# A change to a kernel

A Trainium2 kernel in raw Bass. Each change is traced through the code before it is run; then its result is given, and at the end why.

## The inputs

From the reference program:

~~~python
D_MODEL = 2048
BATCH = 1
SEQ = 256
DEPTH = 1
HEAD_DIM = 128
GRID_W = 64
Q_BLOCK = 128
A_Q_HEADS = 8
A_KV_HEADS = 2
A_GROUP = A_Q_HEADS // A_KV_HEADS
B_HEADS = 8
WIN_ROWS_MAX = 8
WIN_COLS = 16
A_WIDTH = A_Q_HEADS * HEAD_DIM
B_WIDTH = B_HEADS * HEAD_DIM
MIX_WIDTH = A_WIDTH + B_WIDTH
A_KV_WIDTH = A_KV_HEADS * HEAD_DIM
IN_WIDTH = A_WIDTH + 2 * A_KV_WIDTH + 3 * B_WIDTH
D_FF = 4 * D_MODEL
PLE_DIM = 256
ROPE_THETA = 10000.0
ROPE_AXIS_DIM = HEAD_DIM // 2
NORM_EPS = 1e-6
CTX_LEN = 256
D_CONV = D_MODEL // 2
CONV_WIDTH = 31
CONV_PAD = (CONV_WIDTH - 1) // 2
D_HGRN = D_MODEL // 2
HGRN_HEAD_DIM = 128
HGRN_HEADS = D_HGRN // HGRN_HEAD_DIM
HGRN_CHUNK = 64
D_FF_2 = 4 * D_MODEL
N_MOD = 6
EPS = 1e-6
D_IN = 5 * D_HGRN + 2 * D_CONV + 2 * D_MODEL
_drawn_inputs = setup_inputs
def setup_inputs(seed=0):
    out = dict(first_inputs(seed))
    for name, value in second_inputs(seed + 1).items():
        if name != "x":
            out[name + "_2"] = value
    return out
def setup_inputs(seed=0):
    import zlib
    import numpy as np
    out = dict(_drawn_inputs(seed))
    spreads = {}
    factors = {'q_norm': 3.73,
     'k_norm': 3.203,
     'pre_ple_norm': 5.635,
     'ctx_2': 8.0,
     'c_ctx_2': 8.0,
     'b_mod_2': 3.637,
     'norm_pre_mix_2': 5.952,
     'norm_post_mix_2': 7.9,
     'norm_pre_mlp_2': 6.643,
     'norm_post_mlp_2': 7.849,
     'conv_dw_b_2': 64.0,
     'conv_ln_g_2': 64.0,
     'conv_ln_b_2': 200.0,
     'hgrn_lb_logits_2': 8.0,
     'hgrn_norm_g_2': 8.0}
    for name, (base, spread) in spreads.items():
        noise = np.random.default_rng([zlib.crc32(name.encode()), seed]).standard_normal(out[name].shape)
        drawn = base * np.exp(spread * noise) if base else spread * noise
        out[name] = __import__('jax').numpy.asarray(drawn.astype(out[name].dtype))
    for name, factor in factors.items():
        out[name] = (out[name] * factor).astype(out[name].dtype)
    return out
~~~

## The kernel

This version passes the check below. Parts that the changes do not touch are left out, as marked.

~~~python
from contextlib import ExitStack
import numpy as np
import concourse.bass as bass
from concourse import mybir
ALU = mybir.AluOpType
ACT = mybir.ActivationFunctionType
F32 = mybir.dt.float32
F32R = mybir.dt.float32r
I8 = mybir.dt.int8
AX_X = mybir.AxisListType.X
P = 128
T = 256
TH = T // P
# ... lines 14 to 17 left out
GRID = 64
ROWS = T // GRID
# ... lines 20 to 23 left out
RPB_R, RPB_C = 15, 31
WIN = 16
EPS = 1e-6
SCALE = float(HD) ** -0.5
# ... lines 28 to 43 left out
_n = 0
for _g in VEC_GROUPS:
    for _name, _rows in _g:
        COL[_name] = _n
# ... lines 48 to 54 stand in the diff
NORMS = ["norm0", "norm1", "norm2"] + MODS
POSTS = ["post0", "post1", "post2", "post3", "post4"]
ROOTS = ["norm0", "post0", "norm1", "normc", "post1", "norm2", "post2", "norm3", "post3", "norm4", "post4"]
RMS = {k: n for n, k in enumerate(ROOTS)}
WHOLE = {k: n for n, k in enumerate(("norm0", "norm1", "normc", "post1", "norm2"))}
def shape_constants():
    t = np.arange(T)
    n = HD // 4
    freq = (np.float32(10000.0) ** (-np.arange(n, dtype=np.float32) / np.float32(n))).astype(np.float32)
    ar = (t // GRID).astype(np.float32)[:, None] * freq[None]
    ac = (t % GRID).astype(np.float32)[:, None] * freq[None]
    cos = np.concatenate([np.cos(ar), np.cos(ar), np.cos(ac), np.cos(ac)], 1)
    sin = np.concatenate([-np.sin(ar), np.sin(ar), -np.sin(ac), np.sin(ac)], 1)
    rope = np.stack([cos, sin]).astype(np.float32)
    rope = rope.reshape(2, TH, P, HD).transpose(2, 0, 1, 3).reshape(P, -1)
    c = np.arange(P) % GRID
    c0 = np.clip(c - WIN // 2, 0, GRID - WIN)
    kc = np.arange(GRID)
    inside = (kc[None] >= c0[:, None]) & (kc[None] < c0[:, None] + WIN)
    colmask = np.where(inside, 0.0, FAR).astype(np.float32)
    ident = np.eye(P, dtype=np.float32)
    small = np.concatenate([ident, np.ones((P, P), np.float32)], 1)
    j = np.arange(P)[:, None]
    q = np.arange(P)[None]
    split = []
    for m in LEVELS:
        first = np.array([b + i for b in range(0, P, 2 * m) for i in range(m)])
        mid = q // (2 * m) * (2 * m) + m
# ... lines 83 to 97 stand in the diff
        masks.append((s // (2 * m) == tt // (2 * m)) & ((s % (2 * m) < m) != (tt % (2 * m) < m)))
    masks.append(s == tt)
    sums = np.concatenate([x.astype(np.float32) for x in sums], 1)
    masks = np.concatenate([x.astype(np.float32) for x in masks], 1)
    early = np.concatenate([rope, colmask], 1)
    return {"k_small": small, "k_early": np.ascontiguousarray(early),
            "k_sums": np.ascontiguousarray(sums), "k_masks": np.ascontiguousarray(masks)}
def build(nc, I, out):
    ctx = ExitStack()
    with ctx:
        base = nc.sbuf_base + (-nc.sbuf_base) % 64
        limit = nc.sbuf_usable_end
        cursor = [base]
        def at(name, shape, dt, offset):
            size = int(np.prod(shape[1:])) * (1 if dt == I8 else 4)
            assert offset + size <= limit, (name, offset + size, limit)
            return nc.alloc_sbuf_tensor_at(name, shape, dt, offset=offset)
        def sb(name, shape, dt):
            size = int(np.prod(shape[1:])) * (1 if dt == I8 else 4)
            t = at(name, shape, dt, cursor[0])
            cursor[0] += size + (-size) % 32
# ... lines 119 to 121 left out
        K = 1024
        raw = sb("raw", [P, NSLOT, 2, NCH], F32)
        whi_at = cursor[0]
        whi = sb("whi", [P, NSLOT, 2, NCH], F32R)
        wlo_at = cursor[0]
        wlo = sb("wlo", [P, NSLOT, 2, NCH], F32R)
        xhi_at = cursor[0]
        xhi = sb("xhi", [P, KT, T], F32R)
        xlo_at = cursor[0]
        xlo = sb("xlo", [P, KT, T], F32R)
        hhi_at = cursor[0]
        hhi = sb("hhi", [P, KT, T], F32R)
        hlo_at = cursor[0]
        hlo = sb("hlo", [P, KT, T], F32R)
        res_at = cursor[0]
# ... lines 137 to 139 left out
        ones = small[:, P:2 * P]
        cols = sb("cols", [P, NCOL], F32)
        mcol = sb("mcol", [P, 5, KT], F32)
        modT = sb("modT", [P, NMOD * KT, 2], F32)
# ... lines 144 to 149 stand in the diff
        stat = sb("stat", [P, 160], F32)
        ngain_at = cursor[0]
        ngain = sb("ngain", [P, NCH], F32)
        work_at = cursor[0]
# ... lines 154 to 156 left out
        xs = at("xs", [P, TH, D], F32, work_at + 16 * K)
        yrow = at("yrow", [P, TH, D], F32, work_at)
        gbc = at("gbc", [P, D], F32, work_at + 32 * K)
        rrow = at("rrow", [P, TH, NCH], F32, work_at + 32 * K)
        sqrow = at("sqrow", [P, TH, NCH], F32, work_at + 36 * K)
        erow = at("erow", [P, TH, D], F32, work_at + 16 * K)
        trow = at("trow", [P, TH, D], F32, work_at + 16 * K)
        tjunk = at("tjunk", [P, D], F32, work_at + 32 * K)
# ... lines 165 to 167 left out
        gbc4 = at("gbc4", [P, D], F32, work_at + 16 * K)
        ojunk = at("ojunk", [P, TH, NCH], F32, work_at + 24 * K)
        sig = at("sig", [P, TH, NCH], F32, tcol_at)
        rjunk = at("rjunk", [P, TH, NCH], F32, work_at + 44 * K)
        crow = at("crow", [P, TH, D], F32, xhi_at)
        hrow = at("hrow", [P, TH, D], F32, xlo_at)
        prow = at("prow", [P, TH, PLE], F32, work_at + 56 * K)
        vecs = at("vecs", [P, len(VEC_GROUPS), P], F32, work_at + 52 * K)
        xjunk = [at("xjunk0", [P, D], F32, work_at + 4 * K), at("xjunk1", [P, D], F32, work_at + 22 * K)]
        MSLOT = 4
        mraw = at("mraw", [P, MSLOT, 2, NCH], F32, work_at + 40 * K)
# ... lines 179 to 182 left out
        bm = at("bm", [P, TH, B_H, T], F32, work_at + 36 * K)
        NB = B_H * RPB_R * RPB_C
        bias_rows = nc.dram_tensor("bias_rows", (GRID, NB), F32, kind="Internal").ap()
        qkT = at("qkT", [P, 26, T], F32, hhi_at)
        prob = at("prob", [P, 2, TH, T], F32, hhi_at + 26 * K)
        probT = [at("probT0", [P, TH, T], F32, hhi_at + 30 * K), at("probT1", [P, TH, T], F32, work_at + 52 * K)]
        gqk = at("gqk", [P, NA * HD], F32, hhi_at)
        rota = at("rota", [P, 2, SET * HD], F32, hhi_at + 8 * K)
        cv = at("cv", [P, TH, DH], F32, work_at + 32 * K)
        cf = at("cf", [P, 2, TH, DH], F32, work_at)
        lfc = [at("lfc0", [P, TH, DH], F32, work_at + 40 * K), at("lfc1", [P, TH, DH], F32, work_at + 16 * K)]
        S0 = at("S0", [P, 2, DH], F32, work_at + 40 * K)
        lb = at("lb", [P, 2, DH], F32, work_at + 48 * K)
        lt = at("lt", [P, 2, DH], F32, work_at + 40 * K)
        le = at("le", [P, 2, DH], F32, hhi_at + 8 * K)
        mask_rows = at("mask_rows", [P, len(LEVELS) + 1, P], F32, xhi_at)
# ... lines 199 to 202 left out
        cgrow = at("cgrow", [P, 2, TH, NCH], F32, res_at + 8 * K)
        uT = at("uT", [P, HH, T], F32, work_at + 48 * K)
        yT = at("yT", [P, HH, T], F32, res_at + 8 * K)
        ysq = at("ysq", [P, HH, T], F32, res_at)
        uhi = at("uhi", [P, HH, T], F32R, res_at)
        ulo = at("ulo", [P, HH, T], F32R, res_at + 8 * K)
        lnm = at("lnm", [P, T], F32, work_at + 56 * K)
        GW = NCH
        LF = [at("lf0", [P, 2, TH, GW], F32, work_at + 48 * K), at("lf1", [P, 2, TH, GW], F32, hhi_at)]
        LFR = [at("lf0r", [P, 2, TH, GW], F32R, work_at + 48 * K), at("lf1r", [P, 2, TH, GW], F32R, hhi_at)]
        qT = [at("qT0", [P, 2, T], F32, work_at + 56 * K), at("qT1", [P, 2, T], F32, hhi_at + 8 * K)]
        kT = [at("kT0", [P, 2, 2, T], F32, tcol_at), at("kT1", [P, 2, 2, T], F32, hhi_at + 10 * K)]
        qinit = at("qinit", [P, 2, 2, P], F32, hhi_at + 14 * K)
        qfar = at("qfar", [P, 2, 2, P], F32, ngain_at)
        sc = at("sc", [P, 2, 2, TH, P], F32, hlo_at)
# ... lines 218 to 224 stand in the diff
            a, b = max(0, -dd), max(0, dd)
            off = dd if of_input else 0
            if ct < HH // 2:
                return x.rearrange("p (r c) -> p r c", c=GRID)[:, :, a + off:GRID - b + off]
            return x[:, (a + off) * GRID:T + (off - b) * GRID]
# ... lines 230 to 243 stand in the diff
        TB = [4, 5]
        MB = 6
        landed = [sem(f"landed{i}") for i in range(NSLOT)]
        hi_done = sem("hi_done")
        lo_done = sem("lo_done")
        pe_done = sem("pe_done")
# ... lines 250 to 320 left out
        kt_done = sem("kt_done")
# ... lines 322 to 324 left out
        d_done = sem("d_done")
        qk_done = sem("qk_done")
# ... lines 327 to 362 left out
        S = {}
# ... lines 364 to 384 left out
        plan = {}
# ... lines 386 to 400 left out
        stage("pw", 4, 4)
# ... lines 402 to 410 left out
        for name, kinds, c0, per in MOD_PLAN:
            where = [8 * (c0 + j) + u for j, count in enumerate(per) for u in AT[count]]
            assert len(where) == 8 * len(kinds)
            for m, kind in enumerate(kinds):
                both = kind == "b"
                n = n_both if both else n_one
                n_both, n_one = n_both + both, n_one + (not both)
                for r in range(8):
                    a = where[8 * m + r]
                    MOD_AT.setdefault((name, a // 8), {})[a % 8] = len(MODQ)
                    MODQ.append((n, r, n_sum, 2 if both else 1, n_ops))
# ... lines 422 to 433 left out
        def merge(*extras):
            out = {}
            for e in extras:
                for u, f in e.items():
                    out.setdefault(u, []).append(f)
# ... lines 439 to 449 left out
        def slots(table, first, n=8):
            return {s - first: f for s, f in table.items() if first <= s < first + n}
# ... lines 452 to 465 left out
        def _(sp):
# ... lines 467 to 469 left out
            def vector_loads():
                for gi, group in enumerate(VEC_GROUPS):
                    r = 0
                    for name, rows in group if gi else ():
                        if name == "conv_dw_w_2a":
                            src = I["conv_dw_w_2"][0].rearrange("a (b p) -> (a b) p", p=P)[0:128]
                        elif name == "conv_dw_w_2b":
                            src = I["conv_dw_w_2"][0].rearrange("a (b p) -> (a b) p", p=P)[128:248]
                        elif name == "c_ctx_2":
                            src = I[name].rearrange("(b p) -> b p", p=P)
                        else:
                            src = I[name][0].rearrange("(b p) -> b p", p=P)
                        sp.dma_start(vecs[r:r + rows, gi, :], src).then_inc(vec_in, 16)
                        r += rows
            def bias_rows_out():
                sp.dma_start(bias_rows, bass.AP(I["rel_pos_bias"].tensor, 0, [[0, GRID], [1, NB]])).then_inc(bias_copied, 16)
            def head_gains():
                sp.dma_start(gqk[:, 0:A_Q * HD].rearrange("p (h d) -> p h d", d=HD),
                             bass.AP(I["q_norm"].tensor, 0, [[0, P], [0, A_Q], [1, HD]])).then_inc(gqk_in, 16)
                sp.dma_start(gqk[:, A_Q * HD:].rearrange("p (h d) -> p h d", d=HD),
                             bass.AP(I["k_norm"].tensor, 0, [[0, P], [0, A_KV], [1, HD]])).then_inc(gqk_in, 16)
            def tables():
                sp.dma_start(early[:], I["k_early"]).then_inc(early_in, 16)
            def load(src, p, s):
                if not (isinstance(p, int) and p < NSLOT):
                    sp.wait_ge(lo_done, p - (NSLOT - 1))
                sp.dma_start(raw[:, s % NSLOT], src).then_inc(landed[s % NSLOT], 16)
            def chunk(w, p, col, n=8, s=0, extra=()):
                for u in range(n):
                    load(w[:, u, :, bass.ds(col, NCH)], p + u, s + u)
                    if u in extra:
                        extra[u]()
            def bias_load(n):
                r, h = n // B_H, n % B_H
                src = bass.AP(bias_rows.tensor, h * RPB_R * RPB_C + (7 - r) * RPB_C + 15,
                              [[NB - 1, GRID], [RPB_C, ROWS], [1, GRID]])
                dst = bm[GRID * (r % 2):GRID * (r % 2) + GRID, r // 2, h].rearrange("p (a b) -> p a b", a=ROWS)
                sp.dma_start(dst, src).then_inc(bias_in, 16)
# ... lines 508 to 568 left out
        def _(act):
            def split(p, s):
                if isinstance(p, int) and p >= n_pieces:
                    return
                act.wait_ge(landed[s % NSLOT], (p - s % NSLOT) * 4 + 16)
                if not (isinstance(p, int) and p < NSLOT):
                    act.wait_ge(pe_done, p - (NSLOT - 1))
                nc.scalar.activation(whi[:, s % NSLOT], raw[:, s % NSLOT], ACT.Copy).then_inc(hi_done, 1)
            def chunk(p, evac=None, n=8, s=0, extra=(), held=0):
                for u in range(n):
                    if u in extra:
                        extra[u]()
                    if u < n - held:
                        split(p + (3 + u), s + 3 + u)
                if evac:
                    act.wait_ge(pe_done, p + n)
                    evac()
# ... lines 586 to 612 left out
            def c_exps():
                act.wait_ge(vec_cols, 2)
                nc.scalar.activation(stat[:, 64:96], cols[:, COL["c_2"]:COL["c_2"] + 32], ACT.Exp, scale=-1.0).then_inc(c_exp, 1)
# ... lines 616 to 635 left out
            act.wait_ge(pe_done, plan["o"][0])
# ... lines 637 to 642 left out
            def softmax_exp(i):
                act.wait_ge(mx_done, i + 1)
                for th in range(TH):
                    if i < B_H:
                        src, sc = prob[:, i % 2, th], 1.0
                    else:
                        src, sc = ps[:, i % 2, th * T:(th + 1) * T], SCALE
# ... lines 650 to 704 left out
            def mlp(k, u0, scale, extras):
                p0, g0 = plan[k]
                t0 = TG[k][0]
                for i in range(NSB):
                    for j, (kind, c) in enumerate(SEQ):
# ... lines 710 to 724 left out
                        evac = relu if kind == "U" else evac_to(yrow, c * NCH, g) if i == 0 else None
# ... lines 726 to 740 left out
            def mod_high(k, g, dst):
                act.wait_ge(t_free, TG[k][0] + g + 1)
                nc.scalar.activation(dst[:, 2 * g:2 * g + 2], tcol[:, g % 2], ACT.Copy).then_inc(t_hi, 1)
# ... lines 744 to 750 left out
            def lower_bound_in():
                act.wait_ge(m_mul, n_mlp1_ops)
                for n, t in enumerate((lb, lt)):
                    act.dma_start(t[:], bass.AP(I["hgrn_lb_logits_2"].tensor, n * DH, [[0, P], [2 * DH, 2], [1, DH]])).then_inc(lg_in, 16)
            def embedding_in():
# ... lines 756 to 758 left out
                act.dma_start(sums[:].rearrange("p a b -> p (a b)"), I["k_sums"]).then_inc(sums_in, 16)
            def post1_gain():
                act.wait_ge(pe_done, plan["ctx"][0])
# ... lines 762 to 767 left out
            def lb_exps():
                act.wait_ge(lb_diff, 3)
                nc.scalar.activation(le[:], lb[:], ACT.Exp)
                nc.scalar.activation(lt[:], lt[:], ACT.Exp).then_inc(lb_exp, 1)
# ... lines 772 to 774 left out
            def lb_softmax():
                act.wait_ge(lb_log, 1)
                nc.scalar.activation(lb[:], lb[:], ACT.Exp).then_inc(lb_soft, 1)
# ... lines 778 to 784 left out
            def ctx_decay(n):
                act.wait_ge(cs_done, n + 1)
                nc.scalar.activation(lfc[n // 2][:, :, n % 2 * NCH:(n % 2 + 1) * NCH], ps[:, TB[0]:TB[0] + 2], ACT.Exp).then_inc(cs_exp, 1)
# ... lines 788 to 800 left out
            for c in range(5):
                evac = evac_to(cv, c * NCH, ctx_group(c)) if c < 2 else \
                    evac_to(cf[:, (c - 2) // 2], c % 2 * NCH, ctx_group(c), ACT.Exp, -1.0)
                chunk(p0 + 8 * c, evac, extra=slots(ctx_slots, 8 * c))
# ... lines 805 to 837 left out
            for c in range(4):
                chunk(p0 + 8 * c, lambda c=c: gate_out(c, g0 + c), extra=slots(gate_slots, 8 * c))
            chunk(plan["ctxb"][0], evac_to(cf[:, 1], NCH, ctx_group(5), ACT.Exp, -1.0),
                  extra={1: lambda: post2_squares(3), 3: lambda: norm3_squares(0), 4: lambda: norm3_squares(1), 5: lambda: norm3_squares(2),
                         6: lambda: norm3_squares(3), 7: norm3_scale})
            def mask_rows_in():
                act.wait_ge(pe_done, plan["x2"][0])
# ... lines 845 to 849 left out
            def sig_only(dst, col, g):
                def f():
                    for th in range(TH):
                        ins = nc.scalar.activation(dst[:, th, col:col + NCH], ps[:, bank(g) + th], ACT.Sigmoid)
                    ins.then_inc(sig_done, 1)
                return f
            def half_evac(dst, c, g, func=ACT.Copy):
                def f():
                    for th in range(TH):
                        ins = nc.scalar.activation(dst[:, c % 2, th], ps[:, bank(g) + th], func)
# ... lines 860 to 865 left out
            def cast_sums():
                act.wait_ge(cs_done, 4)
                nc.scalar.activation(sums_r[:], sums[:], ACT.Copy).then_inc(sums_cast, 1)
# ... lines 869 to 876 left out
            def forget_out(col_, c, g):
                def f():
                    if c == 2:
                        act.wait_ge(cs_dec, 4)
                    evac_to(rows5[:, RF + (c - 2) // 2], col_, g, ACT.Exp, -1.0)()
                return f
            for c in range(14):
# ... lines 884 to 886 left out
                elif c < 6:
                    f = forget_out(col_, c, g)
                elif c < 10:
                    f = sig_only(rows5[:, RQ + (c - 6) // 2], col_, g)
                elif c < 12:
# ... lines 892 to 896 left out
                chunk(p0 + 8 * c, f, extra=slots(x2_slots, 8 * c))
# ... lines 898 to 921 left out
            def log_forget(hg):
                if hg:
                    act.wait_ge(pe_done, plan["pw"][0])
# ... lines 925 to 928 left out
            def turned_rows(pair, j):
# ... lines 930 to 933 left out
                if pair >= 2:
                    act.wait_ge(qk_done, (pair - 1) * N_S)
                    act.wait_ge(s_done, (pair - 2) * N_S + 1)
                    act.wait_ge(init_done, pair - 1)
                dst = qT[pair % 2][:] if j == 0 else kT[pair % 2][:, j - 1]
                nc.scalar.activation(dst, ps[:, 7 if pair else 6].rearrange("p (a b) -> p a b", a=2), ACT.Copy).then_inc(kt_done, 1)
# ... lines 940 to 945 left out
            early_slots = {0: lambda: centre_taps(0), 5: lambda: u_out(2), 6: lambda: u_out(3),
                           7: lambda: centre_taps(1), 40: ln_means, 42: lambda: log_forget(0), 43: ln_squares,
                           44: lambda: turned_rows(0, 0), 49: lambda: turned_rows(0, 1), 50: lambda: ln_sigmoids(0),
                           51: lambda: ln_sigmoids(1), 52: lambda: ln_affine(0), 53: lambda: ln_affine(1),
                           54: lambda: turned_rows(0, 2), 56: lambda: forget_high(0), 57: ln_high}
            act.wait_ge(masks_done, 1)
            for n, (name, row) in enumerate((("gc", crow), ("gh", hrow))):
# ... lines 953 to 977 stand in the diff
                act.wait_ge(d_done, (pair + 1) * N_E)
                if pair:
                    act.wait_ge(o2_done, pair)
                for hh in range(2):
                    for d in range(2):
                        t = P - 1 if d == 0 else 0
                        ins = nc.scalar.activation(qfar[:, hh, d], qD[:, m % 2, hh, (1 - d) * P:(2 - d) * P], ACT.Copy,
                                                   scale=qinit[:, hh, d, t:t + 1])
# ... lines 986 to 1002 left out
            pw0 = plan["pw"][0]
            for k in range(4):
                exp_step(0, k)
            for pair in range(NPAIR):
                more = pair + 1 < NPAIR
                if more:
                    turned_rows(pair + 1, 0)
                exp_step(pair, 4)
                if more:
                    turned_rows(pair + 1, 1)
# ... lines 1013 to 1022 stand in the diff
                exp_step(pair, 8)
                if more:
# ... lines 1025 to 1038 stand in the diff
                nc.scalar.activation(hhi[:, HH + 2 * g:HH + 2 * g + 2], ps[:, TB[(t0 + g) % 2]].rearrange("p (a b) -> p a b", a=2),
                                     ACT.Copy).then_inc(t_hi, 1)
            def y_high(g):
                t0 = TG["y"][0]
                act.wait_ge(t_done, t0 + g + 1)
                if g == 4:
                    act.wait_ge(pe_done, plan["wo2"][0])
                nc.scalar.activation(hhi[:, 2 * g:2 * g + 2], ps[:, TB[(t0 + g) % 2]].rearrange("p (a b) -> p a b", a=2), ACT.Copy)\
                    .then_inc(t_hi, 1)
            def reload_rows():
                act.wait_ge(pe_done, plan["ho"][0])
                act.dma_start(res[:], scratch).then_inc(reload, 16)
            def gate_row_out(n, j, dst):
                act.wait_ge(gb_done, 4 * n + j + 1)
                nc.scalar.activation(dst[:, j * NCH:(j + 1) * NCH], ps[:, 6 + j % 2], ACT.Copy).then_inc(gb_out, 1)
# ... lines 1054 to 1056 left out
            for c in range(4):
                chunk(pw0 + 4 * c, n=4, extra=slots(pw_slots, 4 * c, 4))
            ho_slots = {4: reload_rows, 8: lambda: y_high(0), 9: lambda: y_high(1), 12: lambda: y_high(2), 13: lambda: y_high(3)}
            for c in range(4):
                chunk(plan["ho"][0] + 4 * c, n=4, extra=slots(ho_slots, 4 * c, 4))
            p0, g0 = plan["wo2"]
            wo_slots = {1: lambda: y_high(4), 2: lambda: y_high(5), 4: lambda: y_high(6), 5: lambda: y_high(7)}
            for c in range(4):
                chunk(p0 + 8 * c, lambda c=c, g=g0 + c: psum_squares("post3", c, g), extra=slots(wo_slots, 8 * c))
# ... lines 1066 to 1082 left out
        def _(pe):
            def turn(t, parts):
                if t >= 2:
                    pe.wait_ge(t_free, t - 1)
                for c, src in parts:
                    ins = nc.tensor.transpose(ps[:, TB[t % 2], c:c + P], src, ident)
# ... lines 1089 to 1092 left out
            def chunk(p, g, hi, lo, n=8, s=0, par=None, inserts=None):
                par = g if par is None else par
                pe.wait_ge(acc_free, g + 1)
                for u in range(n):
                    if inserts and u in inserts:
                        inserts[u]()
                    pe.wait_ge(lo_done, p + (u + 1))
                    for th in range(TH):
                        for k in range(2):
                            kt = 2 * u + k
                            for m, (a, b) in enumerate(((hi, whi), (hi, wlo), (lo, whi))):
                                ins = nc.tensor.matmul(ps[:, bank(par) + th], a[:, kt, th * P:(th + 1) * P],
                                                       b[:, (s + u) % NSLOT, k], start=(kt == 0 and m == 0),
                                                       stop=(kt == 2 * n - 1 and m == 2))
                    ins.then_inc(pe_done, 1)
            def turn_vectors(first, last):
                c = sum(n for group in VEC_GROUPS[:first] for _, n in group)
                for gi, group in enumerate(VEC_GROUPS[first:last], first):
# ... lines 1111 to 1147 left out
            def turn_heads(g, a, b):
                turn(t0 + g, [(j * T + th * P, proj[:, th, c:c + HD]) for j, c in enumerate((a, b)) for th in range(TH)])
# ... lines 1150 to 1222 left out
            def mlp(k, u0, extras):
                p0, g0 = plan[k]
                t0 = TG[k][0]
                for i in range(NSB):
                    for j, (kind, c) in enumerate(SEQ):
# ... lines 1228 to 1239 left out
                        st = (xhi, xlo) if kind == "U" else (hhi, hlo)
                        n = len(SEQ) * i + j
                        chunk(p0 + 8 * n, g0 + n, *st,
                              inserts=merge(extras.get(n, {}), {3: turn_hidden} if j and SEQ[j - 1][0] == "U" else {},
                                            {6: hidden_ready} if kind == "D" and c == 0 else {}, sum_inserts(k, n)))
# ... lines 1245 to 1256 left out
            def context_sums(n):
# ... lines 1258 to 1264 left out
                own = sums[:, SUF_EX if d == 0 else PRE_EX]
# ... lines 1266 to 1287 left out
            for c in range(5):
                chunk(p0 + 8 * c, g0 + c, xhi, xlo, inserts=slots(ctx_slots, 8 * c))
# ... lines 1290 to 1294 left out
            for c in range(4):
                chunk(p0 + 8 * c, g0 + c, hhi, hlo, inserts=slots(gate_slots, 8 * c))
# ... lines 1297 to 1299 left out
            def looped(name, pairs, n=8, st=(hhi, hlo), first=0):
                p0, g0 = plan[name]
                with pe.Fori(0, pairs) as i:
                    for c in (first, first + 1):
# ... lines 1304 to 1316 left out
            for c in range(4):
                chunk(p0 + 8 * c, g0 + c, hhi, hlo, inserts=slots(x2_slots, 8 * c))
            looped("x2", 4, first=4)
            chunk(p0 + 8 * 12, g0 + 12, hhi, hlo)
            def turn_pair(t, src, kt):
                turn(t, [(j * T + th * P, src[:, th, (kt + j) * P:(kt + j + 1) * P]) for j in range(2) for th in range(TH)])
# ... lines 1323 to 1363 left out
            early_slots = {3: lambda: u_turn(2), 4: lambda: u_turn(3), 38: ln_sums, 42: lambda: row_turn(0, 0), 44: ln_variance,
                           46: lambda: row_turn(0, 1), 47: ln_spread, 50: lambda: row_turn(0, 2)}
            for n, name in enumerate(("gc", "gh")):
                pn, gn = plan[name]
# ... lines 1368 to 1374 stand in the diff
                    pe.wait_ge(d_done, e - 1)
                elif e == 1:
                    pe.wait_ge(acc_free, plan["pw"][1] + 2)
                else:
                    pe.wait_ge(sums_cast, 1)
                    pe.wait_ge(t_free, TG["u"][0] + 4)
                if k == 0:
                    pe.wait_ge(lf_lo, pair + 1)
                def parts(hh, d, th):
# ... lines 1384 to 1396 stand in the diff
                            for n, w in enumerate(parts(hh, d, d)):
                                ins = nc.tensor.matmul(ps[:, b, (2 * hh + d) * P:(2 * hh + d + 1) * P], w,
                                                       sums_r[:, (PRE_IN, SUF_IN)[d]], start=n == 0, stop=n == 1)
                ins.then_inc(e_done, 1)
            def score_step(pair, j):
                m = pair * N_S + j
                pe.wait_ge(qk_done, m + 1)
                if m >= 2:
                    pe.wait_ge(s_free, m - 1)
                o, k = ps[:, 2 + m % 2], kD[:, m % 2]
                q = qT[pair % 2] if SSTEPS[j] == "diag" else qD[:, m % 2]
                for hh in range(2):
                    for n in range(2):
                        t = 1 - n if SSTEPS[j] == "cross" else n
                        ins = nc.tensor.matmul(o[:, (2 * hh + n) * P:(2 * hh + n + 1) * P], k[:, hh, n * P:(n + 1) * P],
                                               q[:, hh, t * P:(t + 1) * P], start=True, stop=True)
                ins.then_inc(s_done, 1)
            def out_pair(pair):
                pe.wait_ge(init_done, pair + 1)
                pe.wait_ge(s_free, (pair + 1) * N_S)
                if pair:
                    pe.wait_ge(oc_done, pair)
                for th in range(TH):
                    for hh in range(2):
                        c = (2 * pair + hh) * HD
                        o = ps[:, 6, (th * 2 + hh) * HD:(th * 2 + hh + 1) * HD]
                        terms = [((qinit, qfar)[th][:, hh, 0], S0[:, 0, c:c + HD]),
                                 ((qfar, qinit)[th][:, hh, 1], S0[:, 1, c:c + HD]),
                                 (sc[:, pair % 2, hh, th], rows5[:, RV, th, c:c + HD]),
                                 (cross[:, pair % 2, hh, 1 - th], rows5[:, RV, 1 - th, c:c + HD])]
                        for k, (w, v) in enumerate(terms):
                            ins = nc.tensor.matmul(o, w, v, start=k == 0, stop=k == 3)
                ins.then_inc(o2_done, 1)
            for k in range(4):
                sums_step(0, k)
# ... lines 1432 to 1465 stand in the diff
            def y_turn(g):
                pe.wait_ge(merged, g // 2 + 1)
                turn_pair(TG["y"][0] + g, crow, 2 * g)
            def gate_row(n, k, j):
# ... lines 1470 to 1480 left out
            p0, g0 = plan["pw"]
            pw_slots = {2: lambda: o2_turn(0), 3: lambda: o2_turn(1), 5: lambda: o2_turn(2), 6: lambda: o2_turn(3),
                        8: lambda: gate_row(0, 3, 0), 9: lambda: gate_row(0, 3, 1), 12: lambda: gate_row(0, 3, 2), 13: lambda: gate_row(0, 3, 3)}
            for c in range(4):
                chunk(p0 + 4 * c, g0 + c, uhi, ulo, n=4, inserts=slots(pw_slots, 4 * c, 4))
# ... lines 1486 to 1489 left out
            for c in range(4):
                chunk(p0 + 4 * c, g0 + c, hhi[:, HH:KT], hlo[:, HH:KT], n=4, inserts=slots(ho_slots, 4 * c, 4))
# ... lines 1492 to 1510 left out
        def _(dve):
# ... lines 1512 to 1516 left out
            def split(p, s):
                if isinstance(p, int) and p >= n_pieces:
                    return
                dve.wait_ge(hi_done, p + 1)
                nc.vector.tensor_tensor(wlo[:, s % NSLOT], raw[:, s % NSLOT], whi[:, s % NSLOT].bitcast(F32), ALU.subtract)\
                    .then_inc(lo_done, 1)
            def chunk(p, evac=None, n=8, s=0, extra=(), held=0):
                for u in range(n):
                    if u in extra:
                        extra[u]()
                    if u < n - held:
                        split(p + (3 + u), s + 3 + u)
                if evac:
                    dve.wait_ge(pe_done, p + n)
                    evac()
# ... lines 1532 to 1570 left out
            split(0, 0)
            x_low(1)
            split(1, 1)
            x_low(2)
            split(2, 2)
            in_extra = {0: {1: lambda: x_low(3), 2: lambda: x_low(4), 3: lambda: x_low(5), 4: lambda: x_low(6), 5: lambda: x_low(7),
                            6: x_mean_square}, 1: {4: other_columns}, 3: {1: silu_columns}}
            def rotate(n):
# ... lines 1579 to 1611 left out
                return dict(enumerate([squares, mean_squares, norm_heads, gain, by_cos, lambda: by_sin(0), lambda: by_sin(1), total]))
# ... lines 1613 to 1718 left out
            def mlp(k, extras):
                p0, g0 = plan[k]
                t0, h0 = TG[k]
                for i in range(NSB):
                    for j, (kind, c) in enumerate(SEQ):
# ... lines 1724 to 1735 left out
                        chunk(p0 + 8 * n, down if kind == "D" and i else None,
# ... lines 1737 to 1764 left out
            def scaled_row(k, src, dst):
                dve.wait_ge(rstd_done, RMS[k] + 1)
                nc.vector.tensor_scalar(dst[:, 1], src[:, 1], stat[:, 9:10], None, ALU.mult).then_inc(S["xm", k], 1)
# ... lines 1768 to 1836 left out
            for c in range(5):
                chunk(p0 + 8 * c, extra=merge(slots(ctx_slots, 8 * c), ctx_forget(c - 1) if c > 2 else {}, slots(low2, 8 * c)))
# ... lines 1839 to 1861 left out
            for c in range(4):
                chunk(p0 + 8 * c, extra=merge(ctx_forget(4) if c == 0 else {}, slots(gate_slots, 8 * c)))
# ... lines 1864 to 1877 left out
            for c in range(14):
# ... lines 1879 to 1891 left out
                chunk(p0 + 8 * c, silu if 6 <= c < 10 else None,
                      extra=merge(slots(x2_slots, 8 * c), ctx_forget(5) if c == 1 else x_forget() if 3 <= c <= 6 else
                                  {3: gate_conv} if c == 13 else {}))
            wcol = lambda tap, ct: cols[:, COL["conv_dw_w_2a"] + tap * HH + ct:COL["conv_dw_w_2a"] + tap * HH + ct + 1]
            def taps(first, count):
                for n in range(first, first + count):
# ... lines 1898 to 1929 left out
            early_slots = {1: lambda: taps(0, 4), 2: lambda: gate_conv(13), 41: ln_centre, 46: ln_mean_square, 49: ln_scale, 55: ln_silu,
                           58: lambda: forget_low(0), 59: ln_low}
            for s in range(3, 38):
                early_slots[s] = lambda n=4 * (s - 2): taps(n, 4)
            assert 4 * (37 - 2) + 4 == len(TAPS_OF)
# ... lines 1935 to 1941 stand in the diff
                if m >= 2:
                    dve.wait_ge(s_done, m - 1)
                if pair and j == 1:
                    dve.wait_ge(far_done, pair)
                q, k = qT[pair % 2], kT[pair % 2]
                if kind == "diag":
# ... lines 1948 to 1972 stand in the diff
                if m:
                    dve.wait_ge(s_free, m)
                if j == 0 and pair >= 2:
                    dve.wait_ge(o2_done, pair - 1)
                b = ps[:, 2 + m % 2].rearrange("p (a b) -> p a b", b=P)
                to = sc[:, pair % 2].rearrange("p h t n -> p (h t) n")
                if kind == "diag":
                    ins = nc.vector.tensor_copy(to, b)
                elif kind == "cross":
                    ins = nc.vector.tensor_copy(cross[:, pair % 2].rearrange("p h d n -> p (h d) n"), b)
                else:
                    ins = nc.vector.copy_predicated(to, masks[:, LEVELS.index(kind)].unsqueeze(1).to_broadcast([P, 4, P]), b)
                ins.then_inc(s_free, 1)
            def first_queries(pair):
                dve.wait_ge(d_done, (pair + 1) * N_E)
                dve.wait_ge(far_done, pair + 1)
                nc.vector.tensor_tensor(qinit[:], qT[pair % 2][:].rearrange("p h (d c) -> p h d c", d=2), qinit[:], ALU.mult)\
# ... lines 1990 to 1998 left out
            for pair in range(NPAIR):
                for j in range(N_S):
# ... lines 2001 to 2003 left out
                    elif pair:
                        keep_step(pair - 1, N_S - 1)
# ... lines 2006 to 2009 left out
                        forget_low(pair + 1)
                    if pair and j == 6:
                        out_gated(pair - 1)
# ... lines 2013 to 2019 stand in the diff
                nc.vector.tensor_tensor(hlo[:, HH + 2 * g:HH + 2 * g + 2], ps[:, TB[(t0 + g) % 2]].rearrange("p (a b) -> p a b", a=2),
                                        hhi[:, HH + 2 * g:HH + 2 * g + 2].bitcast(F32), ALU.subtract).then_inc(t_free, 1)
            def y_low(g):
# ... lines 2023 to 2026 left out
            def gated_by(name, dst, extras, add_to=None):
                p0, g0 = plan[name]
                dve.wait_ge(acc_free, g0 + 2)
                for c in range(4):
                    def f(c=c):
                        s = slice(c * NCH, (c + 1) * NCH)
                        nc.vector.tensor_tensor(dst[:, :, s], ps[:, bank(g0 + c):bank(g0 + c) + 2], dst[:, :, s], ALU.mult).then_inc(acc_free, 1)
                        if add_to is not None:
                            dve.wait_ge(acc_free, g0 + c + 3)
                            nc.vector.tensor_tensor(add_to[:, :, s], add_to[:, :, s], dst[:, :, s], ALU.add).then_inc(merged, 1)
                    chunk(p0 + 4 * c, f, n=4, extra=slots(extras, 4 * c, 4))
            gated_by("pw", crow, {0: lambda: out_mean_squares(3), 3: lambda: out_gated(3), 4: lambda: o2_low(0), 5: lambda: o2_low(1),
# ... lines 2039 to 2042 left out
            for c in range(4):
                chunk(p0 + 8 * c, lambda c=c, g=g0 + c: psum_gain("post3", c, g), extra=slots(wo_slots, 8 * c))
# ... lines 2045 to 2072 left out
        def _(pool):
# ... lines 2074 to 2117 left out
            def keys(hg):
# ... lines 2119 to 2124 left out
            keys(0)
            pool.wait_ge(ln_ms, 1)
            nc.gpsimd.tensor_tensor(stat[:, 50:52], stat[:, 48:50], stat[:, 128:130], ALU.pow).then_inc(ln_pow, 1)
            keys(1)
# ... lines 2129 to 2141 left out
def kernel(**inputs):
# ... lines 2143 to 2145 left out
    arrays = {name: np.ascontiguousarray(inputs[name]) for name in INPUTS}
    arrays.update(shape_constants())
    I = {name: nc.dram_tensor(name, a.shape, mybir.dt.from_np(a.dtype), kind="ExternalInput").ap()
         for name, a in arrays.items()}
    out = nc.dram_tensor("out", (1, T, D), F32, kind="ExternalOutput").ap()
# ... lines 2151 to 2153 left out
~~~

## The check

Each version is built for the chip and then run in the instruction-level simulator with its race detector on. The run must end, and the outputs must be finite and agree with the reference within bounds. A version can fail by a data race, a semaphore race, a deadlock, NaN or inf, wrong values, a read of memory that it has not written, or a refusal by the build. The simulator fills memory that was never written with NaN and refuses most reads of bytes that still belong to an earlier tile. The race detector takes semaphore waits and drains, with what follows from them, as order. Queue order serves between TensorE's matmuls and transposes, except in the row-tile case below; on another engine it does not order a compute instruction's write after an earlier compute instruction's read, whatever the distance. It also counts as data races, when nothing orders them, two engines on one PSUM bank and 32-partition quadrant, reads included; two matmuls from different row tiles of one tiling mode into one bank and quadrant; and two Pool instructions in which different Q7 cores both read or both write the same 16 partitions, the cores being counted from each operand's start partition. A wait on an engine's compute instruction covers its earlier compute instructions. Most reads of SBUF or PSUM bytes last written under another tensor's name are refused, padding included.

## Change 1, to the kernel above

~~~diff
--- before.py
+++ after.py
@@ -48,7 +48,7 @@
         _n += _rows
 NCOL = _n
 LEVELS = [64, 32, 16, 8, 4, 2, 1]
-N_SUMS = 2 * (len(LEVELS) - 1) + 8
+N_SUMS = 18
 NHEAD = B_H + A_Q
 HEAD_KT = [A_Q + h for h in range(B_H)] + list(range(A_Q))
 MODS = ["normc", "norm3", "norm4"]
@@ -83,15 +83,13 @@
         second = q >= mid
         fwd = np.where(second, (j >= mid) & (j <= q), (j > q) & (j < mid))
         bwd = np.where(second, (j >= mid) & (j < q), (j >= q) & (j < mid))
-        split.append((fwd[:, np.concatenate([first, first + m])], bwd[:, np.concatenate([first + m, first])]))
+        split.append((fwd[:, np.concatenate([first, first + m])], bwd[:, np.concatenate([first, first + m])]))
     pre_in, suf_ex, suf_in, pre_ex = (np.broadcast_to(x, (P, P)) for x in (j <= q, j > q, j >= q, j < q))
     sums = []
-    for a in range(0, len(LEVELS) - 1, 2):
-        for d in range(2):
-            sums += [split[a][d], split[a + 1][d]]
+    for d in range(2):
+        sums += [split[a][d] for a in range(4)]
     for d, cross in enumerate(((suf_ex, pre_in), (suf_in, pre_ex))):
-        for th in range(TH):
-            sums += [split[-1][d], cross[th]]
+        sums += [cross[0]] + [split[a][d] for a in range(4, len(LEVELS))] + [cross[1]]
     s, tt = j, q
     masks = []
     for m in LEVELS:
@@ -144,6 +142,7 @@
         lev_at = cursor[0]
         sums = sb("sums", [P, N_SUMS, P], F32)
         sums_r = at("sums_r", [P, N_SUMS, P], F32R, lev_at)
+        cursor[0] += 2 * P * 4
         masks = sb("masks", [P, len(LEVELS) + 1, P], I8)
         tcol_at = cursor[0]
         tcol = sb("tcol", [P, 2, 2, T], F32)
@@ -218,7 +217,7 @@
         cross = at("cross", [P, 2, 2, 2, P], F32, hlo_at + 4 * K)
         kD = at("kD", [P, 2, 2, T], F32, hlo_at + 8 * K)
         qD = at("qD", [P, 2, 2, T], F32, hlo_at + 12 * K)
-        dec = [at("dec%d" % n, [P, 2, 4, 2 * TH, P // 2], F32, a + 8 * K) for n, a in enumerate((whi_at, wlo_at))]
+        dec = [at("dec%d" % n, [P, 4, 4, 2 * TH, P // 2], F32, a) for n, a in enumerate((whi_at, wlo_at))]
         TAPS_OF = [(ct, sg * dd) for dd in range(1, TAPS // 2 + 1) for sg in (1, -1) for ct in range(HH // 2)]
         TAPS_OF += [(ct, sg * dd) for dd in range(1, ROWS) for sg in (1, -1) for ct in range(HH // 2, HH)]
         def tap_part(x, ct, dd, of_input):
@@ -230,14 +229,14 @@
         scratch = nc.dram_tensor("x_mid", (P, TH, D), F32, kind="Internal").ap()
         e_scratch = nc.dram_tensor("e_mid", (P, TH, D), F32, kind="Internal").ap()
         NPAIR = HH // 2
-        ESTEPS = [("level", u, h) for u in range(4) for h in range(2)] + [("init", 0, 0)]
+        ESTEPS = [("level", g, h, th) for g in range(2) for h in range(2) for th in range(TH)] + [("init", 0, 0, 0)]
         SSTEPS = ["diag"] + LEVELS + ["cross"]
         N_E, N_S = len(ESTEPS), len(SSTEPS)
-        PRE_IN, SUF_EX, SUF_IN, PRE_EX = (12 + 2 * k + 1 for k in (1, 0, 2, 3))
-        def sums_of(u, d, th):
-            return 2 * (2 * u + d) if u < 3 else 12 + 2 * (2 * d + th)
+        SUF_EX, PRE_IN, SUF_IN, PRE_EX = 8, 12, 13, 17
+        def sums_of(g, d, th):
+            return 4 * d if g == 0 else 8 + 5 * d + th
         def level_of(j):
-            return (j - 1) // 2, (j - 1) % 2
+            return (j - 1) // 4, (j - 1) % 4
         def pair_cols(pair):
             return slice(2 * pair * HD, 2 * (pair + 1) * HD)
         ps = ctx.enter_context(nc.psum_tensor("ps", [P, 8, NCH], F32))
@@ -953,25 +952,29 @@
                 pn, gn = plan[name]
                 for c in range(4):
                     chunk(pn + 8 * c, evac_to(row, c * NCH, gn + c, ACT.Sigmoid), extra=slots(early_slots, 32 * n + 8 * c),
-                          held=1 if n and c == 3 else 0)
+                          held=3 if n and c == 3 else 0)
             def exp_step(pair, k):
-                kind, u, h = ESTEPS[k]
+                kind, g, h, th = ESTEPS[k]
                 e = pair * N_E + k
                 b = EBANK[e % 2]
                 act.wait_ge(e_done, e + 1)
                 if kind == "level":
-                    if pair == 0 and u < 2:
-                        act.wait_ge(pe_done, plan["pw"][0])
-                    elif h == 0:
-                        before = (pair, u - 2) if u >= 2 else (pair - 1, u + 2)
-                        act.wait_ge(qk_done, before[0] * N_S + 2 * before[1] + 3)
-                    src = ps[:, b:b + 2].rearrange("p t (l c) -> p t l c", c=P // 2)
-                    dst = dec[u % 2][:].rearrange("p l r k c -> p k (l r) c")[:, 2 * h:2 * h + 2]
+                    if k % 4 == 0:
+                        if pair == 0:
+                            act.wait_ge(pe_done, plan["pw"][0])
+                        else:
+                            act.wait_ge(qk_done, (pair - 1) * N_S + 5 if g == 0 else pair * N_S)
+                    src = ps[:, b:b + 2].rearrange("p d (i c) -> p d i c", c=P // 2)
+                    dst = dec[g][:].rearrange("p l (s d) k c -> p d (l s) k c", d=2)[:, :, :, 2 * h + th]
+                    if g and th == 0:
+                        nc.scalar.activation(dst[:, :, 0:6], src[:, :, 2:8], ACT.Exp)
+                        nc.scalar.activation(dst[:, :, 6:8], src[:, :, 0:2], ACT.Exp).then_inc(d_done, 1)
+                    else:
+                        nc.scalar.activation(dst, src, ACT.Exp).then_inc(d_done, 1)
                 else:
                     if pair:
                         act.wait_ge(o2_done, pair)
-                    src, dst = ps[:, b], qinit[:].rearrange("p h d c -> p (h d c)")
-                nc.scalar.activation(dst, src, ACT.Exp).then_inc(d_done, 1)
+                    nc.scalar.activation(qinit[:].rearrange("p h d c -> p (h d c)"), ps[:, b], ACT.Exp).then_inc(d_done, 1)
             def far_queries(pair):
                 m = pair * N_S + N_S - 1
                 act.wait_ge(qk_done, m + 1)
@@ -1013,10 +1016,11 @@
                 exp_step(pair, 5)
                 if more:
                     turned_rows(pair + 1, 2)
+                exp_step(pair, 6)
+                if more:
                     forget_high(pair + 1)
                 if pair:
                     out_scaled(pair - 1)
-                exp_step(pair, 6)
                 exp_step(pair, 7)
                 if pair == 0:
                     log_forget(1)
@@ -1025,14 +1029,14 @@
                     exp_step(pair + 1, 0)
                     exp_step(pair + 1, 1)
                 else:
-                    act.wait_ge(qk_done, pair * N_S + 7)
-                    split(pw0 + 2, 2)
+                    act.wait_ge(qk_done, pair * N_S + 5)
+                    for n in range(3):
+                        split(pw0 + n, n)
                 far_queries(pair)
                 if more:
                     exp_step(pair + 1, 2)
+                    exp_step(pair + 1, 3)
                 out_squares(pair)
-                if more:
-                    exp_step(pair + 1, 3)
             def o2_high(g):
                 t0 = TG["o2"][0]
                 act.wait_ge(t_done, t0 + g + 1)
@@ -1368,7 +1372,7 @@
                 for c in range(4):
                     chunk(pn + 8 * c, gn + c, hhi, hlo, inserts=slots(early_slots, 32 * n + 8 * c))
             def sums_step(pair, k):
-                kind, u, h = ESTEPS[k]
+                kind, g, h, t_ = ESTEPS[k]
                 e = pair * N_E + k
                 b = EBANK[e % 2]
                 if e >= 2:
@@ -1384,13 +1388,11 @@
                     c, c2 = (2 * pair + hh) * HD, (pair % 2 * 2 + hh) * HD
                     return rows5r[:, RF + d, th, c:c + HD], LFR[pair // 2][:, d, th, c2:c2 + HD]
                 if kind == "level":
-                    for th in range(TH):
-                        out_of = ps[:, b + th].rearrange("p (l r c) -> p l r c", l=2, r=4)
-                        for d in range(2):
-                            m = sums_of(u, d, th)
-                            for n, w in enumerate(parts(h, d, th)):
-                                ins = nc.tensor.matmul(out_of[:, :, 0:4:3] if d == 0 else out_of[:, :, 1:3], w,
-                                                       sums_r[:, m:m + 2].rearrange("p l (r c) -> p l r c", r=2), start=n == 0, stop=n == 1)
+                    for d in range(2):
+                        m = sums_of(g, d, t_)
+                        for n, w in enumerate(parts(h, d, t_)):
+                            ins = nc.tensor.matmul(ps[:, b + d], w, sums_r[:, m:m + 4].rearrange("p l c -> p (l c)"),
+                                                   start=n == 0, stop=n == 1)
                 else:
                     for hh in range(2):
                         for d in range(2):
@@ -1432,34 +1434,26 @@
             for pair in range(NPAIR):
                 more = pair + 1 < NPAIR
                 score_step(pair, 0)
+                sums_step(pair, 4)
                 if more:
                     row_turn(pair + 1, 0)
                 score_step(pair, 1)
-                sums_step(pair, 4)
+                sums_step(pair, 5)
                 if more:
                     row_turn(pair + 1, 1)
                 score_step(pair, 2)
-                sums_step(pair, 5)
+                sums_step(pair, 6)
                 if more:
                     row_turn(pair + 1, 2)
                 score_step(pair, 3)
-                sums_step(pair, 6)
+                sums_step(pair, 7)
                 score_step(pair, 4)
-                sums_step(pair, 7)
-                score_step(pair, 5)
                 sums_step(pair, 8)
-                score_step(pair, 6)
-                if more:
-                    sums_step(pair + 1, 0)
-                score_step(pair, 7)
-                if more:
-                    sums_step(pair + 1, 1)
-                score_step(pair, 8)
-                if more:
-                    sums_step(pair + 1, 2)
+                for n in range(4):
+                    score_step(pair, 5 + n)
+                    if more:
+                        sums_step(pair + 1, n)
                 out_pair(pair)
-                if more:
-                    sums_step(pair + 1, 3)
             def o2_turn(g):
                 pe.wait_ge(on_done, g + 1)
                 turn_pair(TG["o2"][0] + g, rows5[:, RQ], 2 * g)
@@ -1935,7 +1929,7 @@
             for n, name in enumerate(("gc", "gh")):
                 pn, gn = plan[name]
                 for c in range(4):
-                    chunk(pn + 8 * c, extra=slots(early_slots, 32 * n + 8 * c), held=1 if n and c == 3 else 0)
+                    chunk(pn + 8 * c, extra=slots(early_slots, 32 * n + 8 * c), held=3 if n and c == 3 else 0)
             def decay_step(pair, j):
                 m, kind = pair * N_S + j, SSTEPS[j]
                 b = m % 2
@@ -1948,25 +1942,26 @@
                     dve.wait_ge(kt_done, 3 * pair + 3)
                     nc.vector.tensor_tensor(kD[:, b], k[:, 0], k[:, 1], ALU.add).then_inc(qk_done, 1)
                     return
-                u, l = level_of(j)
-                dve.wait_ge(d_done, pair * N_E + 2 * u + 2)
-                e = dec[u % 2]
+                g, l = level_of(j)
+                dve.wait_ge(d_done, pair * N_E + 4 * g + 4)
+                e = dec[g]
                 if kind == "cross":
                     halves = e[:, l].rearrange("p r (h t) c -> p h t r c", t=TH)
                     two = lambda x: x.rearrange("p h (a c) -> p h a c", a=2)
                     for d in range(2):
                         far, near = slice(d * P, (d + 1) * P), slice((1 - d) * P, (2 - d) * P)
-                        planes = (lambda t: halves[:, :, t, 0:4:3]) if d == 0 else (lambda t: halves[:, :, t, 1:3])
+                        planes = lambda t: halves[:, :, t, d:4:2]
                         nc.vector.tensor_tensor(two(kD[:, b, :, far]), two(k[:, d, :, far]), planes(d), ALU.mult)
                         ins = nc.vector.tensor_tensor(two(qD[:, b, :, near]), two(q[:, :, near]), planes(1 - d), ALU.mult)
                     ins.then_inc(qk_done, 1)
                     return
                 width = 2 * TH * P // 2
-                decays = lambda first: bass.AP(e, (4 * l + first) * width, [[8 * width, P], [kind, width // kind], [width, 2], [1, kind]])
+                decays = lambda first, apart: bass.AP(e, (4 * l + first) * width,
+                                                      [[16 * width, P], [kind, width // kind], [apart * width, 2], [1, kind]])
                 blocks = lambda x: x.rearrange("p h (b s i) -> p (h b) s i", s=2, i=kind)
                 keys = bass.AP(k, 0, [[4 * T, P], [2 * kind, width // kind], [2 * T + kind, 2], [1, kind]])
-                nc.vector.tensor_tensor(blocks(kD[:, b]), keys, decays(0), ALU.mult)
-                nc.vector.tensor_tensor(blocks(qD[:, b]), blocks(q[:]), decays(2), ALU.mult).then_inc(qk_done, 1)
+                nc.vector.tensor_tensor(blocks(kD[:, b]), keys, decays(0, 3), ALU.mult)
+                nc.vector.tensor_tensor(blocks(qD[:, b]), blocks(q[:]), decays(1, 1), ALU.mult).then_inc(qk_done, 1)
             def keep_step(pair, j):
                 m, kind = pair * N_S + j, SSTEPS[j]
                 dve.wait_ge(s_done, m + 1)
@@ -2013,7 +2008,8 @@
             keep_step(NPAIR - 1, N_S - 1)
             first_queries(NPAIR - 1)
             pw0 = plan["pw"][0]
-            split(pw0 + 2, 2)
+            for n in range(3):
+                split(pw0 + n, n)
             def o2_low(g):
                 t0, h0 = TG["o2"]
                 dve.wait_ge(t_hi, h0 + g + 1)
~~~

### Trace

1. Hunks in order.
 - N_SUMS: 2*6+8 = 20 becomes 18.
 - `split` bwd columns are now `[first, first+m]`; `sums` order is rebuilt.
 - `cursor[0] += 2 * P * 4` is added after `sums_r`.
 - `dec` goes from [P,2,4,4,64] at whi/wlo+8K to [P,4,4,4,64] at whi/wlo+0.
 - ESTEPS, sum indices and `level_of` change.
 - ACT: `held` 1 to 3; `exp_step` rewritten; pair loop reordered; three pw splits at the end.
 - PE: `sums_step` writes one bank per direction; pair loop reordered.
 - DVE: `held=3`, `decay_step` indices, three splits at the end.

2. Space. `sums` shrinks by 2*128*4 = 1024 B per partition and the cursor adds 1024 back. Later offsets are unchanged. `dec` is 4*4*4*64*4 = 16 KiB. `whi` is NSLOT*2*512*4 = 4096*NSLOT bytes; `p + 3 + u` and NSLOT-1 suggest NSLOT = 4, so 16 KiB. The old dec covered slots 2 and 3; the new one covers all four.

3. The `sums` order. d=0: indices 0-3 are levels 64,32,16,8 forward; 4-7 the same backward. Then d=0: 8 = suf_ex, 9,10,11 = levels 4,2,1, 12 = pre_in. d=1: 13 = suf_in, 14-16 levels, 17 = pre_ex. The total is 18. SUF_EX=8, PRE_IN=12, SUF_IN=13 and PRE_EX=17 match. `sums_of(1,d,th)` = 8+5d+th: th=0 takes 8..11 (cross, 4, 2, 1); th=1 takes 9..12 (4, 2, 1, cross). For d=1, th=0: 13..16; th=1: 14..17. The largest slice ends at 18, in bounds.

4. Cross placement. Formerly d=0 had th0 -> suf_ex and th1 -> pre_in; d=1 had th0 -> suf_in, th1 -> pre_ex. The new selection is the same.

5. EXP mapping, g=1, th=0: each bank has 8 halves of 64: 0,1 cross, 2..7 the levels 4,2,1. `src[:, :, 2:8]` goes to dst 0:6 and `src[:, :, 0:2]` to 6:8, so cross lands at l=3. th=1: straight. Level order l = 0,1,2,3 = 4,2,1,cross. `level_of(j)`: SSTEPS j=1..7 levels, 8 cross; j=5 -> (1,0), j=8 -> (1,3). Consistent.

6. The dst view. `dec[g]` is [p, l, r, k, c] with r=(s d), d=2, so r = 2s+d. The rearrange gives [p, d, (l s), k, c]; is (l s) mergeable? Stride l = 4*256 = 1024 elements, stride s = 2*256 = 512; l = 2*s, so it merges. Index `2*h+th` on k removes that axis: [p, d, 8, c]. src [p, 2, 8, 64] matches. k = 2h+th agrees with `(h t)`. ACT operands are P plus 3 dims, src strides 512,64,1.

7. Row meaning. i within a level: half s=0 is `first` columns, s=1 is `first+m`. d=0: r=0 first, r=2 second. d=1: r=1 first, r=3 second. fwd: in first-half tokens (j>q)&(j<mid) is the key decay; second-half tokens carry the query decay. bwd: second-half tokens carry (j>=mid)&(j<q), the key decay; first-half carry (j>=q)&(j<mid), the query decay. So keys: fwd first r=0, bwd second r=3. Queries: first-half tokens r=1 (bwd), second-half r=2 (fwd). `decays(0,3)`: s=0 -> r=0, s=1 -> r=3. `decays(1,1)`: s=0 -> 1, s=1 -> 2. Old layout put out columns r=0,3 for forward and bwd as [first+m, first] at 1,2, giving keys r 0,1 and queries 2,3: q first = bwd first = r2, q second = fwd second = r3. The meanings agree.

8. `decays` AP: partition step 16*width, width = 2*2*128//2 = 256: 4096 elements = the row of dec, correct. `(4*l+first)*width` with l up to 3: 12..15 rows. Count width//kind over (k c): for kind=64, 4 blocks; first indexes (k, c) with 64/kind blocks each. `first` columns are all blocks' first halves in order, 64 per 128 tokens. Token (h,t,block,s,i) order matches k=(h t), c = block*m+i. Later step `apart*width` = 768 elements is within the row.

9. Cross planes: `halves` = e[:, l] as [p, h, t, r, c]; `halves[:, :, t, d:4:2]` gives r=d and d+2, that is columns 0-63 and 64-127 of direction d. Cross for d=0, keys of far = slice(0,128), t=0: suf_ex, planes(0). Queries near = slice(128,256) with planes(1) = pre_in. For d=1: keys far th1 with planes(1) = pre_ex; queries near th0 with planes(0) = suf_in. The closure lambda uses the current d immediately, so late binding is harmless. Shape [p,h,2,64] against `two` [p,h,2,64] fits.

10. Did old cross columns match? d=0 old wrote planes 0 and 3, halves of cross in order; d=1 wrote 1 and 2. Same content.

11. PE outputs. `ps[:, b + d]`: 4 matrices*128 = 512 columns, one bank. `start=n==0` clears it, n==1 accumulates. The weights are `parts(h,d,t_)`: rows of direction d, token half th, 128 columns of head. Output partitions are head dims, right for transposed decays. Old output used b+th, two directions per bank with two starts; now one group per bank, simpler. The moving operand `sums_r[:, m:m+4]` merges contiguously; N=512 is legal.

12. EBANK: e%2, banks b,b+1. Its values are in omitted lines; both layouts use b and b+1. The ninth step "init" uses bank b only, as before, and N_E remains 9, so parity, e_done and d_done counts are unchanged: one increment per step.

13. Is the double ACT write with only the last incrementing safe? The two writes touch disjoint dst slots, and a wait on the later instruction covers the earlier. PE reuse of the bank waits `d_done >= e-1`, also covered.

14. dec reuse. DVE reads dec[0] for j=1..4, dec[1] for j=5..8. Exp for pair+1, k=0 waits `qk_done >= pair*N_S + 5` (N_S = 1+7+1 = 9): steps j=0..4 done, the last dec[0] read. k=4 waits `pair*N_S` in own pair terms: all of the previous pair, including cross. Both close. Are steps k=1..3 covered? They follow k=0's wait on the same engine. DVE waits `d_done >= 9*pair + 4g + 4`: 4 after k=3, 8 after k=7. Right.

15. Deadlock, PE order, pair 0: sums 0..3 need d_done e-1. sums(0,2) waits d_done>=1. Then score 0 waits qk 1, sums 4 waits d_done 3. Score 1 needs qk 2, needing d_done 4, from sums 3, issued earlier. Score 4 (j=4) likewise. Score 5 needs d_done 8, from sums 7, issued after score 3. Then sums(1,0) after score 5: e=9 waits d_done>=8, closed by exp k=7. sums(1,1) waits d_done>=9: exp k=8.

16. ACT order, pair 0: exps 0..3, turned_rows(1,0), exp 4, turned_rows(1,1), exp 5, turned_rows(1,2), exp 6, forget_high(1), exp 7, log_forget(1), exp 8, then exp(1,0), exp(1,1), far_queries, exp(1,2), exp(1,3), out_squares. turned_rows(1,j) needs row_turn on PE: PE issues sums 4, row_turn 0, score 1, sums 5, row_turn 1, score 2, sums 6, row_turn 2. Exp 4 needs sums 4, before row_turn 0. Does row_turn(1,0) wait on something ACT supplies only later? Bank 7 use by successive row_turns presumably waits kt_done; sums 5 precedes row_turn 1, and turned_rows(1,0) comes before exp 4. No cycle in visible lines.

17. Exp(1,0) waits qk_done >= 5, needing DVE step 4, satisfied by exp 3 plus s_done. far_queries waits qk_done>=9. DVE decay 8 needs s_done 7 (score 6) and d_done 8. PE: score 5, sums(1,0), score 6, sums(1,1) [d_done 9], score 7, sums(1,2) (e=11, d_done>=10: exp(1,0), before far_queries), score 8 needs qk 9, then sums(1,3) (d_done>=11: exp(1,1), before far_queries). far_queries needs qk 9, hence s_done 7, no dependence on sums(1,2). Exp(1,2),(1,3) need sums(1,2),(1,3), both before out_pair(0). out_pair needs init_done and s_free only. out_squares needs o2_done, and now comes after exp(1,3); it waits on out_pair, issued after sums(1,3). No cycle. `forget_high`/`lf_lo`: sums(pair+1,0) waits `lf_lo >= pair+2`, from DVE forget_low(pair+1) at some j of the omitted lines 2006-2009.

18. Question: is that forget_low placed compatibly? It waits on forget_high(pair+1) on ACT, now after exp 6 rather than before it. exp 6 needs sums 6, issued on PE after score 2. If DVE calls forget_low at some j before decay step supplying qk 3 (j=2), the cycle would be DVE forget_low -> ACT exp 6 -> PE score 2 -> decay 2. Old order: forget_high came after exp 5, whose sums 5 followed score 2 too. The demand (score 2) is unchanged; only sums 6 and row_turn(·,2) are added, and turned_rows(·,2) already preceded forget_high. So no new demand arises there except d_done 5 from exp 4.

19. out_gated(pair-1) at j == 6 needs out_scaled(pair-1), after exp 6 as before demand-wise. In the old code out_scaled came before exp 6; both are now before exp 7. DVE j=5 needs d_done 8 in the pair, exp 7, which needs out_scaled(pair-1) and forget_high first on ACT. Out_scaled needs DVE's mean squares of pair-1 at some omitted j (and a Pool pow). Formerly j=5 needed `2*u+2` = 6 for u=2, exp 5, which preceded out_scaled; j=7 needed d_done 8. Question: do omitted lines 2006-2009 place `out_mean_squares(pair-1)` or forget_low at j=5 or 6? Those lines are partly unchanged: forget_low just above `if pair and j == 6: out_gated`. If mean squares were at j>=5, after decay 5, a cycle would follow: DVE decay 5 -> exp 7 -> out_scaled -> mean squares. The printed lines leave the mean-squares trip open. Keep-steps trail decay steps by one, and the gap to out_gated at j=6 fits a trip no later than about 4.

20. init wait: exp 8 waits `o2_done >= pair`, out_pair(pair-1), which precedes pair's score 0. Closed.

21. Weight slots. held=3: the last gh chunk stages u=0..4, i.e. pieces through p+7; slots 0..2 of pw are deferred. dec[0] overlaps whi, dec[1] overlaps wlo, all slots. pair 0 exp k=0 waits `pe_done >= plan["pw"][0]`, all prior matmuls read; k=4 follows on ACT. Wlo writes by DVE precede those PE reads. Final pair: ACT splits pw0..pw0+2 into whi slots 0..2 after `qk_done >= 27+5`: decay j=0..4 of pair 3 done, dec[0] free. Slot 3 (u=0 of the pw chunk) is on the same queue later. DVE wlo splits follow its own cross reads of dec[1]: the write after earlier DVE reads needs a wait. DVE's split waits `hi_done`; DVE's own cross read at j=8: keep_step(8) waits `s_done >= 36`, which PE issues after `qk_done >= 36`, so it closes. Whi is also written by ACT, whose exp writes precede qk.

22. Old held=1 split pieces 0,1 into slots 0,1 early, while `raw` is not overlapped by dec. SP loads wait `lo_done >= p-3`: piece pw0+3 waits lo_done pw0, now supplied only after the last pair, and it is not needed sooner by SP unless SP's other loads follow (pw and later rows). Old: SP loaded pw0+3 and pw0+4 early and then stalled at pw0+5. Whether SP issues `bias_load`-like or scan inputs after pw0+3 is unprinted; mask and row loads visible here come from ACT.

23. Tile names: whi read by PE after the split writes under `whi`; the slot-3 split writes before its read. Sums reads cover 18 matrices; `k_sums` is [P, 18*128], matching the DMA.

24. Weighing: layout, counts, slot order and PSUM banks all close on printed lines. The riskiest new access is the 16 KiB `dec` over every slot of `whi` and `wlo`, closed by `act.wait_ge(pe_done, plan["pw"][0])` and by `held=3`. The remaining exposure is a cycle through the unprinted place of the mean squares, now that decay 5 waits for exp 7. The printed lines show no fault, so the forecast is a pass.

Verdict before the run: it passes the check (chance of passing: 77 in 100).

### Result

The version failed with a data race.

~~~text
RaceCondition: Single-core race (core 0)
WRITE(kD_130) without proper synchronization with prior op READ(hlo_55) which is PE instruction #8101, but this WRITE is only synchronized with PE instructions through #8098.
Prior Instruction I-14579 :  PE Matmult out=[dt.float32@ps_set:[[4096, 128], [1, 512]]] in=[dt.float32r@whi_50_set:[[4096, 128], [1, 512]], dt.float32r@hlo_55_set+2048:[[4096, 128], [1, 128]]] start_tensor_calc=False stop_tensor_calc=False tile_size=(128, 128) tile_position=(0, 0) 
Current Instruction I-23176 : DVE TensorTensor wait:S[kt_done]>=3 out=[dt.float32@kD_130_set:[[1024, 128], [1, 512]]] in=[dt.float32@kT0_124_set:[[1024, 128], [1, 512]], dt.float32@kT0_124_set+512:[[1024, 128], [1, 512]]] op=AluOpType.add  update:S[qk_done]++1
~~~

## Trying a fix

DVE's first diag sum, `decay_step(0, 0)`, writes `kD[:, 0]` at `hlo_at + 8 * K`, bytes of `hlo` planes 8 and 9. PE #8101 reads offset 2048 = 8*256 elements: plane 8, piece u=4 of the last gh chunk. The write's own wait, `kt_done`>=3, comes from slot 54, before that chunk. Further order came only through splits: with `held=1` the last, pw0+1, followed ACT's `pe_done`>=pw0-2, covering u=5. With `held=3` the last is pw0-1, after `pe_done`>=pw0-4, covering only u=3, which fits #8098. The deferral must stay, since `dec` fills the weight slots. The diag write needs its own PE wait. Later `kD` and `qD` writes follow `d_done`>=4, hence `exp_step`'s wait on pw0.

~~~diff
--- before.py
+++ after.py
@@ -1941,4 +1941,6 @@
                 if kind == "diag":
                     dve.wait_ge(kt_done, 3 * pair + 3)
+                    if pair == 0:
+                        dve.wait_ge(pe_done, plan["pw"][0])
                     nc.vector.tensor_tensor(kD[:, b], k[:, 0], k[:, 1], ALU.add).then_inc(qk_done, 1)
                     return
~~~

The wait covers every matmul of the chunks before pw, so all reads of `hlo` precede the first `kD` write. It cannot close a cycle: PE's last gh piece needs the split of pw0-1, which DVE issues earlier, and nothing in that chunk needs `qk_done`. No count or address changes. What remains is a hidden fault, chiefly a cycle through the unprinted places of `forget_low` and the mean squares against the reordered steps; a pass is the likelier outcome. Chance of passing: 82 in 100.

The patched version passed the check.

The run confirms that the new wait orders the first `kD` write after the `hlo` reads of the chunks before pw; the patched version was not run on a chip. The try's "all reads of `hlo`" means only those, since the `ho` chunks read `hlo` again later. It cures the fault, adding some order: `pe_done` >= pw0-3 would cover u=4, so overlap with u=5 to 7 is given up. "came only through splits" rests partly on the left-out bodies of `forget_low` and `ln_low`. No part of the change is lost, and no hidden deadlock showed.

## Why change 1 failed

The deciding rule is in the check: the race detector takes semaphore waits, with what follows from them, as order. The Trainium skill's big-picture page agrees: engines run independently, and unsynchronised access to the same memory is a real hazard. Before the change the guard was indirect, a by-product of staging weights. A chip may overwrite `hlo` before PE reads it, though not on every timing (not run).

The trace in hindsight. Step 21 went wrong. It took "held=3: the last gh chunk stages u=0..4" only as a question of weight slots and `dec`, and never listed the waits that left DVE's queue with the two splits. No step set `kD` at `hlo_at + 8 * K` against the last reads of `hlo` by `chunk(pn + 8 * c, gn + c, hhi, hlo, ...)`. Step 24's "The printed lines show no fault" was false: the placement of `kD`, its lone `kt_done` wait and the `hlo` reads are all printed.

Step 22 also miscounts. `lo_done` reaches pw0 before the pairs, so the wait of piece pw0+3 is met early and pw0+4 is the one that stalls; formerly pw0+5 passed and pw0+6 stalled.

Step 19's "after exp 6 as before demand-wise" is false: `out_scaled` formerly came before exp 6, as its next sentence says. It also guessed at the place of the mean squares from a "gap" in omitted lines, which closes nothing by itself; the patched version's pass shows that no cycle arose there.

To carry over. When a change postpones or removes staged work such as these splits, list what each of its waits also proved to the instructions that follow on that engine. Recompute how far the other engine is then known to have gone, and compare that with the accesses that follow to bytes that it reads or writes, under whatever tensor name.
